# A change to a kernel

A Trainium2 kernel in raw Bass. Each change is traced through the code before it is run; then its result is given, and at the end why.

## The inputs

From the reference program:

~~~python
D_MODEL = 1024
BATCH = 1
SEQ = 2048
DEPTH = 2
GRID_W = 64
CTX_LEN = 256
D_MIX = D_MODEL
HEAD_DIM = 64
ATT_W = D_MIX // 2
N_HEADS = ATT_W // HEAD_DIM
N_KV_HEADS = 2
GQA_GROUP = N_HEADS // N_KV_HEADS
KV_W = N_KV_HEADS * HEAD_DIM
CONV_W = D_MIX // 4
FOUR_W = D_MIX - ATT_W - CONV_W
FOUR_HEADS = 4
FOUR_HEAD_DIM = FOUR_W // FOUR_HEADS
CONV_K = 31
WINDOW = 128
BLOCK = 128
ROPE_BASE = 10000.0
EPS = 1e-6
NEG_INF = -1e30
SPLITS = (ATT_W, KV_W, KV_W, ATT_W, CONV_W, CONV_W, CONV_W, FOUR_W, FOUR_W)
IN_W = ATT_W + 2 * KV_W + ATT_W + 3 * CONV_W + 2 * FOUR_W
DEPTH_2 = 1
D_INNER = 2 * D_MODEL
CONV_WIDTH = 4
LRU_WIDTH = D_INNER // 4
LRU_HEADS = 8
LRU_HEAD_DIM = LRU_WIDTH // LRU_HEADS
LRU_C = 8.0
HG_WIDTH = D_INNER // 4
HG_HEAD_DIM = 128
HG_HEADS = HG_WIDTH // HG_HEAD_DIM
HG_CHUNK = 64
SSD_WIDTH = D_INNER // 2
SSD_HEAD_DIM = 64
SSD_HEADS = SSD_WIDTH // SSD_HEAD_DIM
SSD_GROUPS = 2
SSD_STATE = 128
SSD_CHUNK = 128
N_IN = sum(SPLIT_SIZES)
def setup_inputs(seed=0):
    out = dict(first_inputs(seed))
    for name, value in second_inputs(seed + 1).items():
        if name != "x":
            out[name + "_2"] = value
    return out
def setup_inputs(seed=0):
    import zlib
    import numpy as np
    out = dict(_drawn_inputs(seed))
    spreads = {}
    factors = {'b_ada': 2.789,
     'norm_g': 8.0,
     'attn_sink': 8.0,
     'conv_b': 8.0,
     'conv_ln_g': 8.0,
     'conv_ln_b': 8.0,
     'b_four': 8.0,
     'ssd_conv_b_2': 2.704,
     'ssd_d_2': 8.0,
     'ssd_norm_w_2': 2.96}
    for name, (base, spread) in spreads.items():
        noise = np.random.default_rng([zlib.crc32(name.encode()), seed]).standard_normal(out[name].shape)
        drawn = base * np.exp(spread * noise) if base else spread * noise
        out[name] = __import__('jax').numpy.asarray(drawn.astype(out[name].dtype))
    for name, factor in factors.items():
        out[name] = (out[name] * factor).astype(out[name].dtype)
    return out
~~~

## The kernel

This version passes the check below. Parts that the changes do not touch are left out, as marked.

~~~python
from contextlib import ExitStack
import numpy as np
import concourse.bass as bass
import concourse.mybir as mybir
F32 = mybir.dt.float32
BF16 = mybir.dt.bfloat16
F32R = mybir.dt.float32r
I32 = mybir.dt.int32
ALU = mybir.AluOpType
ACT = mybir.ActivationFunctionType
AX = mybir.AxisListType
ds = bass.ds
# ... lines 13 to 18 left out
CH = 512
# ... lines 20 to 24 left out
NKV = 2
GQ = NH // NKV
# ... lines 27 to 32 left out
SW = 1024
SH = 16
SG = 2
# ... lines 36 to 38 left out
def wait(eng, sem, value):
    if not (isinstance(value, int) and value <= 0):
        eng.wait_ge(sem, value)
# ... lines 42 to 77 left out
def bcast(ap, n, axis=1):
    a = ap.unsqueeze(axis)
    shape = list(a.shape)
    shape[axis] = n
    return a.broadcast_to(shape)
def modulations(nc, name, sets, inputs):
# ... lines 84 to 89 left out
    with Stage(nc, name) as s:
# ... lines 91 to 98 left out
        turned, eye, done = s.sem("turned"), s.sem("eye"), s.sem("done")
# ... lines 100 to 134 left out
        def _(act):
# ... lines 136 to 140 left out
            for u in range(STEPS):
                if u < NU:
                    act.wait_ge(mm_done, u + 1)
                    wait(act, turned, u - 1)
# ... lines 145 to 151 left out
                if a is not None:
# ... lines 153 to 158 left out
                    nc.scalar.activation(rs[:, a % 2, 0:W], rs[:, a % 2, 0:W], ACT.Exp, scale=-0.5).then_inc(inverted, 1)
        @block.tensor
        def _(pe):
# ... lines 162 to 164 left out
            def turn(u):
# ... lines 166 to 173 left out
                tr.then_inc(turned, 1)
# ... lines 175 to 192 left out
        def _(dve):
# ... lines 194 to 205 left out
            def mods(m):
                cond, w, b, g, mod, gain, ncond = sets[m]
                dve.wait_ge(turned, (m + 1) * NC)
# ... lines 209 to 223 left out
def project(nc, name, h, N, w, runs, source, tables=None, taps4=None, glu=None, taps31=None):
# ... lines 225 to 237 left out
    with Stage(nc, name) as s:
# ... lines 239 to 266 left out
        swapped, turned, led, parted = s.sem("swapped"), s.sem("turned"), s.sem("led"), s.sem("parted")
# ... lines 268 to 271 left out
        def tiles(eng, body, ahead=None, only=None):
# ... lines 273 to 282 left out
            for r, (kind, count, out, scale) in enumerate(runs):
# ... lines 284 to 287 left out
                if only is None or group == only:
                    start = 0
                    if pairs or at == 0:
                        for q in range(min(2, count)):
                            tile(at, q, kind, q, out, n0 + q, scale, last=final and count == q + 1)
                        start = 1
                    end = pairs - (1 if final and count % 2 == 0 else 0)
                    if end > start:
                        with eng.Fori(start, end, 1) as i:
                            for q in range(2):
                                tile(i + at, q, kind, i * 2 + q, out, i * 2 + (n0 + q), scale)
                    if end < pairs and pairs > 1:
                        for q in range(2):
                            n = (pairs - 1) * 2 + q
                            tile(at + pairs - 1, q, kind, n, out, n0 + n, scale, last=q == 1)
                    if count % 2 and (at or count > 1):
                        tile(at + pairs, 0, kind, count - 1, out, n0 + count - 1, scale, last=True)
# ... lines 305 to 307 left out
        def _(sp):
# ... lines 309 to 320 left out
            def load(kind, it, q, n, out, nth, scale):
# ... lines 322 to 333 left out
        def _(pe):
# ... lines 335 to 349 left out
            def products(kind, it, q, n, out, nth, scale):
# ... lines 351 to 364 left out
        def _(act):
            def lead(it, q):
                if soon and isinstance(it, int) and (it, q) == (1, 0):
                    heads()
                act.wait_ge(w_in[q], it * 16 + 16)
                wait(act, mm_done, it * 2 + (q - 1))
                nc.scalar.activation(wp[:, q, 0], wt[:, q], ACT.Copy).then_inc(led, 1)
            def heads():
                for c in range(NCH):
                    for k in range(KT):
                        act.wait_ge(scaled, c * KT + k + 1)
                        nc.scalar.activation(h[:, 0, k, c * W:(c + 1) * W], xs[c % 2][:, k], ACT.Identity, bias=shift[:, k:k + 1]).then_inc(headed, 1)
            def empty(kind, it, q, n, out, nth, scale):
                t = it * 2 + q
                if isinstance(t, int) and t == 0 and not soon:
                    heads()
# ... lines 381 to 388 left out
                if kind == "decay":
# ... lines 390 to 392 left out
                    nc.scalar.activation(ob[:, q], ps[:, q, :N], ACT.Sigmoid, scale=-1.0)
                    e1 = ub[:, q, 0:N]
                    nc.scalar.activation(e1, ps[:, q, :N], ACT.Abs).then_inc(absd, 1)
                    for n, (fn, scale, bias) in enumerate(((ACT.Exp, -1.0, 0.0), (ACT.Ln, 1.0, 1.0))):
                        act.wait_ge(absd, nth * 3 + (n + 1))
                        nc.scalar.activation(e1, e1, fn, scale=scale, bias=bias).then_inc(absd, 1)
# ... lines 399 to 406 left out
                elif kind in ("conv", "conv_silu"):
                    nc.scalar.activation(ub[:, q, TAPS - 1:], ps[:, q, :N], ACT.Copy).then_inc(emptied, 1)
# ... lines 409 to 412 left out
                else:
                    if not (isinstance(it, int) and it <= kept):
                        act.wait_ge(stored[q], it * 16 - kept * 16)
                    nc.scalar.activation(ob[:, q], ps[:, q, :N], kind, scale=scale).then_inc(emptied, 1)
# ... lines 417 to 421 left out
        def _(dve):
# ... lines 423 to 441 left out
            def conv4(kind, it, q, n, out, nth, scale):
# ... lines 443 to 452 left out
            def decay(kind, it, q, n, out, nth, scale):
# ... lines 454 to 470 left out
            def multiply(kind, it, q, n, out, nth, scale):
# ... lines 472 to 485 left out
            def turn(kind, it, q, n, out, nth, scale):
# ... lines 487 to 489 left out
                for c in range(NCH):
                    cc = slice(c * W, (c + 1) * W)
                    m = nth * NCH + c
                    wait(dve, turned, m * 3 - 3)
                    nc.vector.stream_shuffle(rot[:, c % 2], ps[:, q, cc], swap).then_inc(swapped, 1)
                    stt(ob[:, q, cc], ps[:, q, cc], scale, cs[:, 0, cc], ALU.mult, ALU.mult).then_inc(turned, 1)
                    dve.wait_ge(swapped, m + 1)
                    stt(rot[:, c % 2], rot[:, c % 2], scale, cs[:, 1, cc], ALU.mult, ALU.mult).then_inc(turned, 1)
                    dve.wait_ge(turned, m * 3 + 2)
                    nc.vector.tensor_tensor(ob[:, q, cc], ob[:, q, cc], rot[:, c % 2], ALU.add).then_inc(turned, 1)
                dve.wait_ge(turned, nth * 3 * NCH + 3 * NCH)
# ... lines 501 to 505 left out
        def _(pool):
# ... lines 507 to 509 left out
            def store(kind, it, q, n, out, nth, scale):
# ... lines 511 to 530 left out
def context_keys(nc, name, N, source, wk_d, wv_d, k_out, v_out):
    x_d, row_d, gain, shift = source
    NT, KH = N // P, KT // 2
    with Stage(nc, name) as s:
# ... lines 535 to 564 left out
        def _(act):
            for i in range(2):
                act.wait_ge(w_in[i], 16)
                nc.scalar.activation(wp[:, i, 0], wt[:, i], ACT.Copy).then_inc(led, 1)
# ... lines 569 to 571 left out
            for i in range(2):
                act.wait_ge(mm_done, i + 1)
                nc.scalar.activation(ob[:, i], ps[:, i, 0:N], ACT.Copy).then_inc(emptied, 1)
# ... lines 575 to 601 left out
def attention(nc, name, N, q_d, kc_d, vc_d, sink_d, gate_d, out_d, k_d=None, v_d=None, mask_d=None):
# ... lines 603 to 617 left out
    with Stage(nc, name) as s:
# ... lines 619 to 629 left out
        psS, psT, psO = s.ps("S", [P, 2, 2 * CH]), s.ps("T", [P, 2, CH]), s.ps("O", [P, 2, CH])
# ... lines 631 to 635 left out
        turned, led, freed, summed, gated, signed = (
            s.sem(x) for x in ("turned", "led", "freed", "summed", "gated", "signed"))
# ... lines 638 to 686 left out
        def _(pool):
# ... lines 688 to 703 left out
            def widen(b):
                pool.wait_ge(inverted, b + 1)
                pool.wait_ge(qparted, 2 * min(b + 2, NB))
                wait(pool, turned, (b - 2) * TU + SPREAD + 1)
                pool.tensor_copy(wide[:, b % 2], bcast(rden[:, b % 2], HD, 2)).then_inc(widened, 1)
# ... lines 709 to 723 left out
        def _(pe):
# ... lines 725 to 740 left out
            def turn(b, u):
# ... lines 742 to 747 left out
                tr.then_inc(turned, 1)
# ... lines 749 to 759 left out
            def spread(b):
# ... lines 761 to 765 left out
                tr.then_inc(turned, 1)
# ... lines 767 to 779 left out
        def _(act):
            def key_heads(p):
                c0, c1 = cuts[p]
                act.wait_ge(k_in[p], 32)
                nc.scalar.activation(kA[:, :, c0:c1], kf[:, :, c0:c1], ACT.Copy).then_inc(kled, 1)
            def query_heads(b, half):
# ... lines 786 to 788 left out
                nc.scalar.activation(qs[:, b % 2, part], qf[:, b % 2, part], ACT.Copy).then_inc(qled, 1)
            def exps(b, hh):
                n = b * NH + hh
                act.wait_ge(maxed, n + 1)
                if hh == 0:
                    wait(act, turned, (b - 2) * TU + place(U - 1) + 1)
                nc.scalar.activation(prob[:, b % 2, hh], psS[:, n % 2, S0:S0 + NK], ACT.Exp, bias=nm[:, b % 2, hh:hh + 1], scale=-1.0,
# ... lines 796 to 799 left out
            def heads(b, u):
                n, m = b * TU + place(u), b * U + u
                act.wait_ge(turned, n + 1)
                wait(act, summed, m - 3)
                nc.scalar.activation(pT[:, m % 4, 0], psT[:, n % 2], ACT.Copy).then_inc(led, 1)
            def value_heads(g):
                act.wait_ge(v_in, 32 if win else 16)
                nc.scalar.activation(vs[:, :, 0, 2 * g * HD:(2 * g + 1) * HD], vf[:, :, g * HD:(g + 1) * HD], ACT.Copy).then_inc(vled, 1)
# ... lines 808 to 821 left out
            for t in range(STEPS):
                b, u = divmod(t, SL)
                if u < U and b < NB:
                    heads(b, u)
# ... lines 826 to 834 left out
        def _(dve):
# ... lines 836 to 840 left out
            def maxima(b, hh):
# ... lines 842 to 848 left out
                nc.vector.tensor_tensor_reduce(out=S, in0=S, in1=m, scale=1.0, scalar=nsink[:, 1, hh:hh + 1],
# ... lines 850 to 866 left out
            def scale_gate(b):
                n = b * TU + SPREAD
                dve.wait_ge(turned, n + 1)
# ... lines 870 to 913 left out
def fourier(nc, name, N, u_d, tab_d, headtab_d, wf_d, bf_d, gate_d, out_d):
# ... lines 915 to 926 left out
    with Stage(nc, name) as s:
# ... lines 928 to 946 left out
        NORM = 1.0 / np.sqrt(N * FH)
# ... lines 948 to 969 left out
        def _(dve):
# ... lines 971 to 978 left out
            add, sub, mul = ALU.add, ALU.subtract, ALU.mult
# ... lines 980 to 982 left out
            else:
# ... lines 984 to 1000 left out
                stt(gr[:, 2], t8[:, 2], r, d(0), mul, add)
                stt(gr[:, 6], t8[:, 2], -r, d(0), mul, add)
                stt(gi[:, 2], t8[:, 3], -r, d(2), mul, sub)
                stt(gi[:, 6], t8[:, 3], -r, d(2), mul, add).then_inc(bins, 1)
# ... lines 1005 to 1008 left out
                for pair in ((1, 3), (5, 7)):
                    for m in (1, 2, 3):
                        for k in pair:
                            co, si = float(np.cos(np.pi * m * k / 8)), float(np.sin(np.pi * m * k / 8))
                            step(stt(gr[:, k], pq[:, m - 1], co, t8[:, 8] if m == 1 else gr[:, k], mul, add))
                            s4 = int(round(np.sin(np.pi * k / 2)))
                            if m == 1:
                                step(stt(gi[:, k], pq[:, m + 2], -si, t8[:, 12], mul, sub if s4 > 0 else add))
                            else:
                                step(stt(gi[:, k], pq[:, m + 2], -si, gi[:, k], mul, add))
# ... lines 1019 to 1030 left out
            for c in range(NCH):
                for m in range(2):
# ... lines 1033 to 1036 left out
                    stt(ob[:, c % 2, m, :W], psW[:, k % 4, :W], bf[:, m:m + 1], gate[:, m, c * W:(c + 1) * W], add, mul).then_inc(gated, 1)
        @block.scalar
        def _(act):
            act.wait_ge(wdone, 1)
            for cs in range(2):
                for ct in range(2):
                    last = nc.scalar.activation(wcs[:, cs, ct], psW[:, 2 * cs + ct, 0:C2], ACT.Copy,
                                                scale=float(NORM if cs == 0 else -NORM))
# ... lines 1045 to 1087 left out
def tokens_conformer(nc, name, h, N, w, NW, outs, y, lg_d, lb_d, gate_d, out_d):
# ... lines 1089 to 1092 left out
    with Stage(nc, name) as s:
# ... lines 1094 to 1171 left out
        def _(act):
# ... lines 1173 to 1186 left out
            for k in range(KT):
                act.wait_ge(w_in[k % NWB], 16 * (k // NWB + 1))
                nc.scalar.activation(wp[:, 0, k], wt[:, k % NWB], ACT.Copy).then_inc(led, 1)
# ... lines 1190 to 1193 left out
            for t in range(max(NT, 3 * NCH + 2)):
                if t < NT:
# ... lines 1196 to 1198 left out
                    nc.scalar.activation(ob[:, t % 4], ps[:, t % 4, :NW], ACT.Copy).then_inc(emptied, 1)
# ... lines 1200 to 1234 left out
def project_out(nc, name, N, y_d, w_d, gate, x_d, KY, out_d, row_d=None, middle=None, base=None, last_gain=None, y_gain=None, later=None):
# ... lines 1236 to 1248 left out
    with Stage(nc, name) as s:
# ... lines 1250 to 1323 left out
        def _(act):
            def weights(u):
# ... lines 1326 to 1328 left out
                nc.scalar.activation(wp[:, u % NW, 0], wt[:, u % 2], ACT.Copy).then_inc(led, 1)
            def piece(c, p):
# ... lines 1331 to 1333 left out
                if y_gain is None:
                    nc.scalar.activation(y[:, c % 2, 0, p * KP:(p + 1) * KP], yr[:, m % 2], ACT.Copy).then_inc(yled, 1)
                    return
                for i in range(KP):
                    k = p * KP + i
                    ins = nc.scalar.activation(y[:, c % 2, 0, k], yr[:, m % 2, i], ACT.Copy, scale=y_gain[:, k:k + 1])
                ins.then_inc(yled, 1)
            def root(c):
# ... lines 1342 to 1347 left out
                nc.scalar.activation(rs[:], rs[:], ACT.Exp, scale=-0.5).then_inc(rooted if middle or last_gain else finished, 1)
            def root_again(c):
# ... lines 1350 to 1352 left out
                nc.scalar.activation(tm[:], tm[:], ACT.Exp, scale=-0.5).then_inc(rooted, 1)
# ... lines 1354 to 1472 left out
        def _(dve):
# ... lines 1474 to 1528 left out
            def modulation(j):
                dve.wait_ge(mw_in[j % NMW], 16 * (j // NMW + 1))
                dve.wait_ge(silued, m_n)
                for n in range(m_n):
                    wait(dve, dotted, j * m_n + n)
                    out = mw[:, j % NMW] if products is None else products[:]
                    nc.vector.tensor_tensor_reduce(out=out, in0=mw[:, j % NMW], in1=mc[:, n], scale=1.0, scalar=0.0,
# ... lines 1536 to 1573 left out
def tokens_lru(nc, name, h, N, w, NW, out, x_d, wa_d, ba_d, wx_d, bx_d, lam_d, gate_d, out_d):
# ... lines 1575 to 1578 left out
    with Stage(nc, name) as s:
        wt, wp = s.sb("w", [P, 2, NW]), s.sb("wp", [P, 2, KT, NW], F32R)
        ob = s.sb("ob", [P, 2, NW])
        A, R, I, T = (s.sb(n, [P, 2, HN]) for n in ("A", "R", "I", "T"))
# ... lines 1583 to 1646 left out
        def _(act):
            def empty(t):
# ... lines 1649 to 1651 left out
                nc.scalar.activation(ob[:, t % 2], ps[:, t % 4, :NW], ACT.Copy).then_inc(emptied, 1)
            def head(k):
                act.wait_ge(w_in[k % 2], 16 * (k // 2 + 1))
                nc.scalar.activation(wp[:, 0, k], wt[:, k % 2], ACT.Copy).then_inc(led, 1)
# ... lines 1656 to 1658 left out
            nc.scalar.activation(z[:, 0], z[:, 1], ACT.Exp, scale=-1.0).then_inc(small, 1)
# ... lines 1660 to 1662 left out
            for u in range(U):
# ... lines 1664 to 1671 left out
                nc.scalar.activation(T[:, q], R[:, q], ACT.Tanh, scale=dec[:, 1, k:k + 1])
                nc.scalar.activation(R[:, q], R[:, q], ACT.Exp, scale=dec[:, 0, k:k + 1]).then_inc(expd, 1)
# ... lines 1674 to 1744 left out
def mixers(nc, name, q_d, k_d, cum_d, kc_d, v_d, hgate_d, mask_d, hout_d,
           x_d, z_d, dt_d, bias_d, alog_d, skip_d, tri_d, neg_d, sel_d, rows_d, sout_d):
    N, H = SEQ, HGH
    C = N // P
# ... lines 1749 to 1752 left out
    SHG = SH // SG
    HP = SW // SH
# ... lines 1755 to 1757 left out
    with Stage(nc, name) as s:
        hq, hk = (s.sb(n, [P, 3, H, P]) for n in ("q", "k"))
        both = s.sb("cum", [P, 3 * 2 * H * P + P])
        hkc, hc = (both[:, 0:3 * 2 * H * P].rearrange("p (d w h t) -> p d w h t", d=3, w=2, h=H)[:, :, w] for w in range(2))
        X, S = s.sb("X", [P, 2, NX, H, P]), s.sb("S", [P, 2, H, P])
# ... lines 1763 to 1767 left out
        E, L = s.sb("E", [P, 4, GT, P]), s.sb("L", [P, 2, SHG, P])
        CB, Btok = s.sb("CB", [P, 2, P]), s.sb("Btok", [P, 2, P])
        xdt, xw = s.sb("xdt", [P, 2, SHG, HP]), s.sb("xw", [P, 2, SHG, HP])
        t1, xD, o = s.sb("t1", [P, GT, P]), s.sb("xD", [P, 2, GT, P]), s.sb("o", [P, 4, GT, P])
        sq, rs, state = s.sb("sq", [P, 2, GT, P]), s.sb("rs", [P, P]), s.sb("state", [P, SG, SHG, HP])
# ... lines 1773 to 1775 left out
        dt, dA, ctok, wdt, dec, tmp = (s.sb(n, [P, C, SH]) for n in ("dt", "dA", "ctok", "wdt", "dec", "tmp"))
# ... lines 1777 to 1781 left out
        psB, psX, psM, psY = (s.ps(n, [P, CH]) for n in ("psB", "psX", "psM", "psY"))
        const_in, dt_in, sel_in, mask_in, set_up, eye = (s.sem(n) for n in ("const_in", "dt_in", "sel_in", "mask_in", "set_up", "eye"))
        rounded, filled = s.sem("rounded"), s.sem("filled")
        turned_dt, small, dts, cums, rowsT, row_hi, row_nc, row_lo, row_set = (
            s.sem(n) for n in ("turned_dt", "small", "dts", "cums", "rowsT", "row_hi", "row_nc", "row_lo", "row_set"))
# ... lines 1787 to 1792 left out
        crossed, turned, spread, expd, moved, widened, xtimed, weighted, etimed = (
            s.sem(n) for n in ("crossed", "turned", "spread", "expd", "moved", "widened", "xtimed", "weighted", "etimed"))
        intered, scaled, skipped, yed, joined, mixed, gated, squared, summed, logged, rooted, normed = (
            s.sem(n) for n in ("intered", "scaled", "skipped", "yed", "joined", "mixed", "gated", "squared", "summed", "logged", "rooted", "normed"))
        updated, decayed, stated = (s.sem(n) for n in ("updated", "decayed", "stated"))
# ... lines 1798 to 1820 left out
        def _(sp):
# ... lines 1822 to 1833 left out
            def uload(u):
                c, g, r = u // 2, u % 2, u % 4
                wait(sp, gated, u - 3)
                wait(sp, updated, u - 3)
# ... lines 1838 to 1853 left out
            def eload(u):
# ... lines 1855 to 1857 left out
                for w in range(2):
                    src = rows_d[2, g * SHG:(g + 1) * SHG, at(c)].rearrange("(a w) t -> w a t", w=2)[w]
                    sp.dma_start(E[w * HP:(w + 1) * HP, r], src.unsqueeze(0).broadcast_to([HP, GT, P])).then_inc(e_in[r], 16)
# ... lines 1861 to 1892 left out
        def _(pool):
# ... lines 1894 to 1916 left out
            def widen(u, j):
                pool.wait_ge(moved, u + 1)
                pool.wait_ge(expd, 2 * u + j + 1)
                part = L[:, u % 2, 4 * j:4 * j + 4]
                tt(part, part, bcast(CB[:, u % 2], 4), ALU.mult).then_inc(widened, 1)
            def gate(u):
                pool.wait_ge(mixed, u + 1)
                tt(o[:, u % 4], o[:, u % 4], zb[:, u % 4], ALU.mult).then_inc(gated, 1)
            def store(u):
                c, g = u // 2, u % 2
                pool.wait_ge(normed, u + 1)
                pool.dma_start(sout_d[g * GT:(g + 1) * GT, :, at(c)].rearrange("a p t -> p a t"), o[:, u % 4]).then_inc(s_out[u % 4], 16)
            def hstore(c):
                pool.wait_ge(hscaled, c + 1)
                pool.dma_start(hout_d[:, :, at(c)].rearrange("h p t -> p h t"), ho[:, c % 2]).then_inc(h_out[c % 2], 16)
            for n in range(NM):
                product(0, n)
            for T in range(TICKS + 1):
                u, lv = unit(T), levels(T)
                back = unit(T - 1)
                ahead = lambda i: product(lv[i][0] + 1, lv[i][1]) if lv[i] and lv[i][0] + 1 < C else None
                if unit(T - 3) is not None:
                    store(unit(T - 3))
                if late(T - 1) is not None:
                    hstore(late(T - 1))
                ahead(0)
                if u is not None:
                    widen(u, 0)
                ahead(1)
                if back is not None:
                    gate(back)
                if u is not None:
                    widen(u, 1)
                ahead(2)
                ahead(3)
            for r in range(4):
                pool.wait_ge(s_out[r], 16 * (U // 4))
            for r in range(2):
                pool.wait_ge(h_out[r], 16 * (C // 2))
        @block.scalar
        def _(act):
            def hexps(c, n):
                q, d = c % 2, c % 3
                if n < LEVELS:
                    act.wait_ge(differed, c * LEVELS + n + 1)
                    x = X[:, q, n].rearrange("p h t -> p (h t)").rearrange("p (g b m) -> p g b m", b=2, m=P >> (n + 1))
                    k, w = (x[:, :, b, 0] if n == LEVELS - 1 else x[:, :, b] for b in range(2))
                    nc.scalar.activation(k, k, ACT.Exp, scale=-1.0)
                    nc.scalar.activation(w, w, ACT.Exp).then_inc(hexpd, 1)
                    return
                act.wait_ge(h_in[d], 64 * (c // 3 + 1))
                wait(act, houted, c - 1)
                nc.scalar.activation(X[:, q, LEVELS], hc[:, d], ACT.Exp).then_inc(hexpd, 1)
                for h in range(H):
                    ins = nc.scalar.activation(X[:, q, LEVELS + 1, h], hkc[:, d, h], ACT.Exp, scale=-1.0, bias=hc[:, d, h, P - 1:P])
                ins.then_inc(hexpd, 1)
                wait(act, hstated, c - 1)
                nc.scalar.activation(last[:, q], hc[:, d, :, P - 1], ACT.Exp).then_inc(hexpd, 1)
            def keys(c):
                act.wait_ge(kturned, c + 1)
                wait(act, hupdated, c)
                nc.scalar.copy(ktok[:], psK[:]).then_inc(kmoved, 1)
            def hsquare(c):
                act.wait_ge(hgated, c + 1)
                wait(act, hsummed, c)
                nc.scalar.activation(hsq[:].rearrange("p h t -> p (h t)"), psO[:], ACT.Square).then_inc(hsquared, 1)
            def hroot(c):
                act.wait_ge(hsummed, c + 1)
                wait(act, hscaled, c)
                nc.scalar.activation(hrs[:], psM[:, 3 * P:4 * P], ACT.Ln, bias=eps[:, 0:1]).then_inc(hlogged, 1)
                act.wait_ge(hlogged, c + 1)
                nc.scalar.activation(hrs[:], hrs[:], ACT.Exp, scale=-0.5).then_inc(hrooted, 1)
            def spreads(u):
                act.wait_ge(e_in[u % 4], 32 * (u // 4 + 1))
                nc.scalar.activation(E[:, u % 4], E[:, u % 4], ACT.Exp, scale=-1.0).then_inc(etimed, 1)
            def exps(u, j):
                act.wait_ge(spread, 2 * u + j + 1)
                wait(act, yed, u - 1)
                nc.scalar.activation(L[:, u % 2, 4 * j:4 * j + 4].rearrange("p h t -> p (h t)"), psB[:], ACT.Exp).then_inc(expd, 1)
            def moves(u):
                act.wait_ge(turned, u + 1)
                wait(act, widened, 2 * (u - 1))
# ... lines 1999 to 2004 stand in the diff
                wait(act, joined, u - 1)
                for a in range(GT):
                    ins = nc.scalar.activation(xD[:, u % 2, a], xs[:, u % 4, a], ACT.Copy, scale=skip[:, g * GT + a:g * GT + a + 1])
                ins.then_inc(skipped, 1)
            def square(u):
                act.wait_ge(gated, u + 1)
                wait(act, summed, u - 1)
                nc.scalar.activation(sq[:, u % 2], o[:, u % 4], ACT.Square).then_inc(squared, 1)
            def root(u):
                act.wait_ge(summed, u + 1)
                wait(act, normed, u)
                nc.scalar.activation(rs[:], psM[:, 2 * P:3 * P], ACT.Ln, bias=eps[:, 0:1]).then_inc(logged, 1)
                act.wait_ge(logged, u + 1)
                nc.scalar.activation(rs[:], rs[:], ACT.Exp, scale=-0.5).then_inc(rooted, 1)
            def row_heads(r):
                cc = slice(r * CH, (r + 1) * CH)
                act.wait_ge(rowsT, r + 1)
                act.wait_ge(filled, 3)
                nc.scalar.activation(A[0:SH, cc], (psY, psB)[r % 2][0:SH], ACT.Copy, scale=-1.0).then_inc(row_hi, 1)
            def row_rests(r):
                cc = slice(r * CH, (r + 1) * CH)
                act.wait_ge(row_lo, r + 1)
                nc.scalar.activation(A[32:32 + SH, cc], lrow[:, r % 2], ACT.Copy).then_inc(row_set, 1)
            nc.scalar.preload_act_table_set("natural_log_exp_and_others")
            for n in range(3):
                hexps(0, n)
            act.wait_ge(const_in, 80)
            nc.scalar.activation(alog[:], alog[:], ACT.Exp).then_inc(small, 1)
            act.wait_ge(dts, 1)
            nc.scalar.activation(tmp[:], dt[:], ACT.Abs).then_inc(small, 1)
            act.wait_ge(small, 2)
            nc.scalar.activation(tmp[:], tmp[:], ACT.Exp, scale=-1.0).then_inc(small, 1)
            act.wait_ge(small, 3)
            nc.scalar.activation(tmp[:], tmp[:], ACT.Ln, bias=1.0).then_inc(small, 1)
            for n in range(3, LEVELS + 1):
                hexps(0, n)
            act.wait_ge(sel_in, 32)
            for b in range(2):
                nc.scalar.activation(Bm[:, b].rearrange("r q t -> r (q t)"), L[0:ROWS].rearrange("p a h t -> p (a h t)"), ACT.Copy).then_inc(filled, 1)
            nc.scalar.activation(A[:].rearrange("r (b t) -> r b t", b=4), bcast(xdt[0:ROWS, 0].rearrange("p h e -> p (h e)"), 4), ACT.Copy).then_inc(filled, 1)
            act.wait_ge(eye, 2)
            nc.scalar.activation(identR[:], ident[:], ACT.Copy)
            nc.scalar.activation(negR[:], neg[:], ACT.Copy).then_inc(rounded, 1)
            act.wait_ge(set_up, 6)
            act.wait_ge(filled, 3)
            for T in range(TICKS + 1):
                u, lv = unit(T), levels(T)
                back = unit(T - 1)
                ahead = lambda i: hexps(lv[i][0] + 1, lv[i][1]) if lv[i] and lv[i][0] + 1 < C else None
                if T == 0:
                    act.wait_ge(dts, 5)
                    nc.scalar.activation(wdt[:], wdt[:], ACT.Exp).then_inc(small, 1)
                    nc.scalar.activation(dec[:].rearrange("p c h -> p (c h)"), psM[:, 0:C * SH], ACT.Exp).then_inc(small, 1)
                    row_heads(0)
                    row_heads(1)
                if T == 1:
                    row_heads(2)
                    row_heads(3)
                if u is not None:
                    spreads(u)
# ... lines 2065 to 2070 stand in the diff
                    exps(u, 1)
                ahead(1)
                if T < 2:
                    row_rests(2 * T + 1)
                if tail(T) is not None:
                    hsquare(tail(T))
                if T % 2 == 1 and T < 2 * C:
                    keys(T // 2)
                if u is not None:
                    skips(u)
                if back is not None:
                    square(back)
                ahead(2)
                if unit(T - 2) is not None:
                    root(unit(T - 2))
                if late(T) is not None:
                    hroot(late(T))
                ahead(3)
        @block.vector
        def _(dve):
            ts, tt, stt = nc.vector.tensor_scalar, nc.vector.tensor_tensor, nc.vector.scalar_tensor_tensor
            mul, add, sub = ALU.mult, ALU.add, ALU.subtract
            def difference(c, n):
                if n >= LEVELS:
                    return
                q, d = c % 2, c % 3
                if n == 0:
                    dve.wait_ge(h_in[d], 64 * (c // 3 + 1))
                    wait(dve, houted, c - 1)
                m, size = P >> (n + 1), H * P
                terms = both[:, d * 2 * size:d * 2 * size + 2 * (size + m)].rearrange("p (b s) -> p b s", b=2)[:, :, 0:size]
                terms = terms.rearrange("p b (g r) -> p b g r", r=2 * m)[:, :, :, 0:m].rearrange("p b g m -> p g b m")
                edge = both[:, (d * 2 + 1) * size:(d * 2 + 2) * size].rearrange("p (g r) -> p g r", r=2 * m)[:, :, m - 1:m]
                x = X[:, q, n].rearrange("p h t -> p (h t)").rearrange("p (g b m) -> p g b m", b=2, m=m)
                tt(x, terms, edge.unsqueeze(3).broadcast_to([P, size // (2 * m), 2, m]), sub).then_inc(differed, 1)
            def pick(c, n):
                dve.wait_ge(levelled, c * NM + n + 1)
                wait(dve, houted, c - 1)
                wait(dve, picked, c * NM + n)
                if n < LEVELS:
                    chosen = queries(bcast(mask[:, n], H), n)
                    nc.vector.copy_predicated(queries(S[:, c % 2], n), chosen, scores(n)).then_inc(picked, 1)
                    return
                nc.vector.copy_predicated(S[:, c % 2], bcast(mask[:, n], H), psL[:, n % 2].rearrange("p (h t) -> p h t", h=H)).then_inc(picked, 1)
            def hgates(c):
                dve.wait_ge(houted, c + 1)
                dve.wait_ge(hg_in[c % 2], 16 * (c // 2 + 1))
                wait(dve, h_out[c % 2], 16 * (c // 2))
                tt(ho[:, c % 2], psO[:].rearrange("p (h t) -> p h t", h=H), hgate[:, c % 2], mul).then_inc(hgated, 1)
            def hupdate(c):
                dve.wait_ge(hupdated, c + 1)
                dve.wait_ge(hexpd, (c + 1) * NE)
                wait(dve, hstated, c)
                for h in range(H):
                    ins = stt(hstate[:, c % 2, h], hstate[:, 1 - c % 2, h], last[:, c % 2, h:h + 1], psK[:, h * P:(h + 1) * P], mul, add)
                ins.then_inc(hstated, 1)
            def hscale(c):
                dve.wait_ge(hrooted, c + 1)
                tt(ho[:, c % 2], ho[:, c % 2], bcast(hrs[:], H), mul).then_inc(hscaled, 1)
            def heads(t, u):
                return t[:, u // 2, u % 2 * SHG:(u % 2 + 1) * SHG]
            def xtimes(u):
                dve.wait_ge(turned, u + 1)
# ... lines 2134 to 2141 stand in the diff
                wait(dve, s_out[u % 4], 16 * (u // 4))
                y = o[:, u % 4]
                tt(y, psY[:].rearrange("p (a t) -> p a t", a=GT), xD[:, u % 2], add).then_inc(joined, 1)
                dve.wait_ge(joined, u + 1)
                tt(y, y, t1[:], add).then_inc(mixed, 1)
            def scale(u):
                dve.wait_ge(intered, u + 1)
                dve.wait_ge(etimed, u + 1)
                wait(dve, mixed, u)
                tt(t1[:], psY[:].rearrange("p (a t) -> p a t", a=GT), E[:, u % 4], mul).then_inc(scaled, 1)
            def norm(u):
                dve.wait_ge(rooted, u + 1)
                tt(o[:, u % 4], o[:, u % 4], bcast(rs[:], GT), mul).then_inc(normed, 1)
            def advance(u):
                g = u % 2
                dve.wait_ge(intered, u + 1)
                wait(dve, stated, u - 1)
                tt(state[:, g], state[:, g], bcast(heads(dec, u), HP, 2), mul).then_inc(decayed, 1)
                dve.wait_ge(decayed, u + 1)
                dve.wait_ge(updated, u + 1)
                tt(state[:, g], state[:, g], psX[:].rearrange("p (h e) -> p h e", h=SHG), add).then_inc(stated, 1)
            def row_full(r):
                dve.wait_ge(row_hi, r + 1)
                if r >= 2:
                    dve.wait_ge(row_set, r - 1)
                    dve.wait_ge(row_out[r - 2], 48)
                cc = slice(r * CH, (r + 1) * CH)
                ts(nrow[:, r % 2], (psY, psB)[r % 2][0:SH], -1.0, None, mul).then_inc(row_nc, 1)
                dve.wait_ge(row_nc, r + 1)
                tt(lrow[:, r % 2], nrow[:, r % 2], A[0:SH, cc].bitcast(F32), sub).then_inc(row_lo, 1)
            nc.vector.memset(S[:], 0.0).then_inc(set_up, 1)
            nc.vector.memset(hstate[:], 0.0).then_inc(set_up, 1)
            nc.vector.memset(state[:], 0.0).then_inc(set_up, 1)
            nc.vector.memset(ones[:], 1.0).then_inc(set_up, 1)
            nc.vector.memset(mean[:], 1.0 / (GT * P)).then_inc(set_up, 1)
            nc.vector.memset(eps[:], EPS).then_inc(set_up, 1)
            for n in range(3):
                difference(0, n)
            dve.wait_ge(const_in, 80)
            dve.wait_ge(turned_dt, 1)
            tt(dt[:], psX[:, 0:C * SH].rearrange("p (c h) -> p c h", h=SH), bcast(bias[:], C), add).then_inc(dts, 1)
            for n in range(3, LEVELS):
                difference(0, n)
            dve.wait_ge(dts, 1)
            dve.wait_ge(small, 4)
            stt(dt[:], dt[:], 0.0, tmp[:], ALU.max, add).then_inc(dts, 1)
            dve.wait_ge(dts, 2)
            stt(dA[:], dt[:], -1.0, bcast(alog[:], C), mul, mul).then_inc(dts, 1)
            dve.wait_ge(set_up, 6)
            dve.wait_ge(mask_in, 16)
            dve.wait_ge(cums, 1)
            nc.vector.tensor_copy(ctok[:].rearrange("p c h -> p (c h)"), psX[:, C * SH:2 * C * SH]).then_inc(dts, 1)
            dve.wait_ge(dts, 4)
            tt(wdt[:].rearrange("p c h -> p (c h)"), psM[:, 0:C * SH], ctok[:].rearrange("p c h -> p (c h)"), sub).then_inc(dts, 1)
            for T in range(TICKS + 1):
                u, lv = unit(T), levels(T)
                back = unit(T - 1)
                def hg(i):
                    if lv[i]:
                        c, n = lv[i]
                        pick(c, n)
                        if c + 1 < C:
                            difference(c + 1, n)
                hg(0)
                if T < 2:
                    row_full(2 * T)
                if T == 0:
                    dve.wait_ge(small, 5)
                    tt(wdt[:], wdt[:], dt[:], mul).then_inc(dts, 1)
                    dve.wait_ge(dts, 6)
                    dve.wait_ge(small, 6)
                if tail(T) is not None:
                    hgates(tail(T))
                    hupdate(tail(T))
                if u is not None:
                    xtimes(u)
                hg(1)
                if T < 2:
                    row_full(2 * T + 1)
                if back is not None:
                    join(back)
                hg(2)
                if u is not None:
                    scale(u)
                    advance(u)
                hg(3)
                if unit(T - 2) is not None:
                    norm(unit(T - 2))
                if late(T) is not None:
                    hscale(late(T))
        @block.tensor
        def _(pe):
            mm = nc.tensor.matmul
            def level(c, n):
                q, d = c % 2, c % 3
                if n < LEVELS:
                    pe.wait_ge(hmult, c * NM + n + 1)
                else:
                    pe.wait_ge(h_in[d], 64 * (c // 3 + 1))
                wait(pe, picked, c * NM + n - 1)
                for h in range(H):
                    if n < LEVELS:
                        ins = mm(scores(n)[:, h], X[:, q, n, h], queries(X[:, q, n], n)[:, h], start=True, stop=True)
                    else:
                        ins = mm(psL[:, n % 2, h * P:(h + 1) * P], hk[:, d, h], hq[:, d, h], start=True, stop=True)
                ins.then_inc(levelled, 1)
            def keys(c):
                pe.wait_ge(hexpd, c * NE + LEVELS + 2)
                wait(pe, hstated, c)
                for h in range(H):
                    ins = nc.tensor.transpose(psK[:, h * P:(h + 1) * P], X[:, c % 2, LEVELS + 1, h], ident[:])
                ins.then_inc(kturned, 1)
            def output(c):
                q = c % 2
                pe.wait_ge(picked, (c + 1) * NM)
                pe.wait_ge(hmult, (c + 1) * NM)
                pe.wait_ge(v_in[q], 16 * (c // 2 + 1))
                wait(pe, hstated, c)
                wait(pe, hsquared, c)
                for h in range(H):
                    out = psO[:, h * P:(h + 1) * P]
                    mm(out, v[:, q, h * P:(h + 1) * P], S[:, q, h], start=True, stop=False)
                    ins = mm(out, hstate[:, 1 - q, h], X[:, q, LEVELS, h], start=False, stop=True)
                ins.then_inc(houted, 1)
                pe.wait_ge(kmoved, c + 1)
                for h in range(H):
                    ins = mm(psK[:, h * P:(h + 1) * P], ktok[:, h * P:(h + 1) * P], v[:, q, h * P:(h + 1) * P], start=True, stop=True)
                ins.then_inc(hupdated, 1)
            def turn(u):
                r = u % 4
                pe.wait_ge(u_in[r], 64 * (u // 4 + 1))
                wait(pe, moved, u)
                if u >= 3:
                    pe.wait_ge(logged, u - 2)
                if late(u + LAG - 1) is not None:
                    pe.wait_ge(hlogged, late(u + LAG - 1) + 1)
                mm(psM[:, 0:P], Bt[:, r], Ct[:, r], start=True, stop=True)
                nc.tensor.transpose(psM[:, P:2 * P], Bt[:, r], ident[:])
                wait(pe, stated, u)
                for a in range(GT):
                    ins = nc.tensor.transpose(psX[:, a * P:(a + 1) * P], xs[:, r, a], ident[:])
                ins.then_inc(turned, 1)
            def exponents(u, j):
                c, g = u // 2, u % 2
                pe.wait_ge(b_in[c % 2], 16 * (c // 2 + 1))
                wait(pe, expd, 2 * u + j)
                mm(psB[:], A[:, at(c)], Bm[:, c % 2, 2 * g + j], start=True, stop=False)
                mm(psB[:], identR[:], bcast(negR[:], 4), start=False, stop=True).then_inc(spread, 1)
            def inside(u):
                pe.wait_ge(widened, 2 * u + 2)
                pe.wait_ge(xtimed, u + 1)
                pe.wait_ge(scaled, u + 1)
                for h in range(SHG):
                    rows = slice(h % 2 * HP, h % 2 * HP + HP)
                    ins = mm(psY[rows, h // 2 * P:(h // 2 + 1) * P], xdt[:, u % 2, h], L[:, u % 2, h], start=True, stop=True)
                ins.then_inc(yed, 1)
            def between(u):
                wait(pe, joined, u)
                wait(pe, stated, u - 1)
                for a in range(GT):
# ... lines 2302 to 2307 stand in the diff
            def total(u):
                pe.wait_ge(squared, u + 1)
                for a in range(GT):
                    ins = mm(psM[:, 2 * P:3 * P], mean[:], sq[:, u % 2, a], start=(a == 0), stop=(a == GT - 1))
                ins.then_inc(summed, 1)
            def htotal(c):
                pe.wait_ge(hsquared, c + 1)
                for h in range(H):
                    ins = mm(psM[:, 3 * P:4 * P], mean[:], hsq[:, h], start=(h == 0), stop=(h == H - 1))
                ins.then_inc(hsummed, 1)
            def rows(r):
                if r >= 2:
                    pe.wait_ge(row_nc, r - 1)
                for i in range(4):
                    ins = nc.tensor.transpose((psY, psB)[r % 2][0:SH, i * P:(i + 1) * P], ctok[:, 4 * r + i], ident[:])
                ins.then_inc(rowsT, 1)
            pe.wait_ge(eye, 2)
            pe.wait_ge(dt_in, 16)
            for c in range(C):
                ins = nc.tensor.transpose(psX[:, c * SH:(c + 1) * SH], dtT[:, c * P:(c + 1) * P], ident[0:SH, 0:SH])
            ins.then_inc(turned_dt, 1)
            pe.wait_ge(set_up, 6)
            pe.wait_ge(const_in, 80)
            pe.wait_ge(dts, 3)
            mm(psX[:, C * SH:2 * C * SH], tri[:], dA[:].rearrange("p c h -> p (c h)"), start=True, stop=True)
            mm(psM[:, 0:C * SH], ones[:], dA[:].rearrange("p c h -> p (c h)"), start=True, stop=True).then_inc(cums, 1)
            for T in range(TICKS + 1):
                u, lv = unit(T), levels(T)
                back = unit(T - 1)
                if lv[0]:
                    level(*lv[0])
                if T < 2:
                    if T == 0:
                        pe.wait_ge(dts, 4)
                    rows(2 * T)
                    rows(2 * T + 1)
                if T == 1:
                    pe.wait_ge(small, 6)
                    pe.wait_ge(rounded, 1)
                if tail(T) is not None:
                    output(tail(T))
                if u is not None:
                    if u == 0:
                        pe.wait_ge(row_nc, 4)
                        pe.wait_ge(row_set, 4)
                    turn(u)
                    exponents(u, 0)
                if lv[1]:
                    level(*lv[1])
                if T % 2 == 1 and T < 2 * C:
                    keys(T // 2)
                if back is not None:
                    inside(back)
                if lv[2]:
                    level(*lv[2])
                if u is not None:
                    exponents(u, 1)
                if u is not None:
                    pe.wait_ge(moved, u + 1)
                if unit(T - 2) is not None:
                    wait(pe, logged, unit(T - 2))
                if T >= 3:
                    wait(pe, hlogged, min(T // 2 - 1, C))
                if late(T) is not None:
                    htotal(late(T))
                if unit(T - 2) is not None:
                    total(unit(T - 2))
                if u is not None:
                    between(u)
                    update(u)
                if lv[3]:
                    level(*lv[3])
def load_constants(nc, loads, one, zeros):
    with Stage(nc, "init") as s:
        z = s.sb("z", [P, P])
        loaded, zeroed, padded = s.sem("loaded"), s.sem("zeroed"), s.sem("padded")
        block = s.block()
        @block.vector
        def _(dve):
            nc.vector.memset(one, 1.0)
# ... lines 2388 to 2397 left out
def program(nc, t, out):
# ... lines 2399 to 2401 left out
    with ExitStack() as keep:
# ... lines 2403 to 2418 left out
        for l in range(DEPTH):
# ... lines 2420 to 2422 left out
            for part in ("c", ""):
# ... lines 2424 to 2430 left out
                with ExitStack() as mixer:
                    cy = mixer.enter_context(nc.sbuf_tensor(f"cy{n}", [P, 2, N], F32))
                    with nc.sbuf_tensor(f"h{n}", [P, 2, KT, N], F32R) as h:
                        q, u = dram(f"q{n}", [4, P, N]), dram(f"u{n}", [N // P, P, 2 * P])
                        gates, y = dram(f"gates{n}", [8, P, N]), dram(f"y{n}", [8, P, N])
                        turn = ACT.Copy if part else "rope"
# ... lines 2437 to 2450 left out
                fourier(nc, f"four{n}", N, u, t[f"fourier{N}"], t["heads"], t["w_four"][l], t["b_four"][l], gates[6:8], y[6:8])
# ... lines 2452 to 2464 left out
        with nc.sbuf_tensor("h_2", [P, 2, KT, SEQ], F32R) as h:
            project(nc, "in_2", h, SEQ, t["w_in_2"], [("conv", 4, ax, 1.0), ("conv_silu", 12, xbc, 1.0), ("decay", 4, (hk, hcum, hkc), 1.0),
                                                      (ACT.Silu, 20, gates, 1.0), (ACT.Copy, 1, dt, 1.0)],
# ... lines 2468 to 2484 left out
    before, after = np.where(r >= q, 0.0, -NEG), np.where(r <= q, 0.0, -NEG)
# ... lines 2486 to 2532 left out
def head_order():
    heads = [g * GQ + j for j in range(GQ) for g in range(NKV)]
    return np.concatenate([np.arange(h * HD, (h + 1) * HD) for h in heads])
def layout(a):
# ... lines 2537 to 2543 left out
    t = {
# ... lines 2545 to 2556 left out
        "rope": rope_tables(), "window": window_masks(), "heads": head_table(),
# ... lines 2558 to 2588 left out
~~~

## The check

Each version is built for the chip and then run in the instruction-level simulator with its race detector on. The run must end, and the outputs must be finite and agree with the reference within bounds. A version can fail by a data race, a semaphore race, a deadlock, NaN or inf, wrong values, a read of memory that it has not written, or a refusal by the build. The simulator fills memory that was never written with NaN and refuses most reads of bytes that still belong to an earlier tile.

## Change 1, to the kernel above

~~~diff
--- before.py
+++ after.py
@@ -1999,6 +1999,15 @@
                 nc.scalar.copy(CB[:, u % 2], psM[:, 0:P])
                 wait(act, updated, u - 1)
                 nc.scalar.copy(Btok[:, u % 2], psM[:, P:2 * P]).then_inc(moved, 1)
+            def weigh(u):
+                c, g = u // 2, u % 2
+                act.wait_ge(xtimed, u + 1)
+                act.wait_ge(dts, 6)
+                wait(act, updated, u - 1)
+                for h in range(SHG):
+                    n = g * SHG + h
+                    ins = nc.scalar.activation(xw[:, u % 2, h], psX[:, h * HP:(h + 1) * HP], ACT.Copy, scale=wdt[:, c, n:n + 1])
+                ins.then_inc(weighted, 1)
             def skips(u):
                 g = u % 2
                 act.wait_ge(u_in[u % 4], 64 * (u // 4 + 1))
@@ -2065,6 +2074,8 @@
                     exps(u, 0)
                     moves(u)
                 ahead(0)
+                if u is not None:
+                    weigh(u)
                 if T < 2:
                     row_rests(2 * T)
                 if u is not None:
@@ -2134,8 +2145,6 @@
                 x = psX[:].rearrange("p (h e) -> p h e", h=SHG)
                 wait(dve, yed, u - 1)
                 tt(xdt[:, u % 2], x, bcast(heads(dt, u), HP, 2), mul).then_inc(xtimed, 1)
-                wait(dve, updated, u - 1)
-                tt(xw[:, u % 2], x, bcast(heads(wdt, u), HP, 2), mul).then_inc(weighted, 1)
             def join(u):
                 dve.wait_ge(yed, u + 1)
                 dve.wait_ge(skipped, u + 1)
@@ -2302,6 +2311,7 @@
                     ins = mm(psY[:, a * P:(a + 1) * P], state[:, u % 2, 2 * a:2 * a + 2].rearrange("p h e -> p (h e)"), Ct[:, u % 4], start=True, stop=True)
                 ins.then_inc(intered, 1)
             def update(u):
+                pe.wait_ge(xtimed, u + 1)
                 pe.wait_ge(weighted, u + 1)
                 pe.wait_ge(moved, u + 1)
                 mm(psX[:], Btok[:, u % 2], xw[:, u % 2].rearrange("p h e -> p (h e)"), start=True, stop=True).then_inc(updated, 1)
~~~

### Trace

1. Hunks in order.
 - Scalar, new `weigh(u)`: waits on `xtimed`, `dts`, `updated`; reads PSUM `psX` and SBUF `wdt`; writes `xw[:, u % 2]` in eight pieces; increments `weighted`.
 - Scalar loop: `weigh(u)` goes between `ahead(0)` and `row_rests(2 * T)`, after `moves(u)`.
 - Vector `xtimes`: loses `wait(dve, updated, u - 1)` and the `xw` multiply with its `weighted` increment.
 - Tensor `update`: gains `pe.wait_ge(xtimed, u + 1)` before the `weighted` wait.

2. Shapes and values. SG = 2, SH = 16, SW = 1024, so SHG = 8 and HP = 64. `psX` is `[P, CH]` with CH = 512, which is 2 KiB of fp32, one whole bank. For h = 0 the input is columns 0:64, for h = 7 columns 448:512; the output `xw[:, u % 2, h]` is `[P, 64]`. The scale is `wdt[:, c, n:n + 1]`, `[P, 1]`, with n = g*8 + h. For u = 5: c = 2, g = 1, n runs 8 to 15. The old code took `heads(wdt, 5)`, which is `t[:, 2, 8:16]`. The product is the same per element, so no index has slipped.

3. Operand legality. The Trainium skill's ScalarE page gives `func(scale * in + bias)` with a `[128,1]` pointer scale, and PSUM is a permitted source for that engine. `wdt` is allocated with the fp32-default form and the output goes to SBUF, so no narrow PSUM write arises. Copy is named as filler present in every table set, so the preloaded set holds.

4. Is `wdt` final when the scalar engine reads it? Increments of `dts`, all on vector: bias add 1, softplus sum 2, `dA` 3, `ctok` 4, subtraction 5, and at T == 0 `tt(wdt[:], wdt[:], dt[:], mul).then_inc(dts, 1)` 6. The multiply itself waits `small` 5, the scalar Exp of `wdt`. `act.wait_ge(dts, 6)` therefore names exactly the last writer. No later printed line writes `wdt`.

5. Is `psX` valid and unshared during `weigh`? `turn(u)` transposes into it and increments `turned`; `xtimes(u)` waits `turned` u + 1, reads it, and increments `xtimed`. `weigh` waits `xtimed` u + 1, so the vector read is complete before the scalar read starts: two engines reading one bank at once would be a collision, and this wait excludes it. The next writer is `update(u)`, which waits `weighted` u + 1. The next vector access is `advance(u)`, behind `updated` u + 1. The next `turn(u + 1)` waits `stated` u + 1, from that `advance`. The chain turn, xtimes, weigh, update, advance, turn is fully ordered.

6. Does one increment on the eighth activation cover the first seven? The scalar queue is strict FIFO and the pieces are pipelined in order on one engine; the increment is attached to the last write. The `update` matmul then sees all 512 columns.

7. `xw` slot reuse. `xw[:, u % 2]` was last read by `update(u - 2)`. `wait(act, updated, u - 1)`: for u = 0 and 1 it is skipped (values -1 and 0), and both slots are fresh; for u = 2 it asks for 1, which `update(0)` gives; for u = 31 it asks for 30, `update(29)`. This is the exact boundary and it is right.

8. What else did the removed vector wait protect? It stood before the `xw` write only. `xdt` has its own `wait(dve, yed, u - 1)`: `inside(u - 2)` was its last reader. Moreover `advance(u - 1)` has already waited `updated` u on the same queue, so vector was past that value anyway.

9. Does `weighted` keep a single source? The vector increment is gone and the scalar one comes once per unit, so after unit u it is u + 1. `update(u)` waits u + 1. No other printed line increments it.

10. Deadlock, first units. Does `weigh` wait on something that needs a later scalar instruction? `turn(0)` needs `row_nc` 4 and `row_set` 4, whose last steps are `row_full(3)` and `row_rests(3)` at T = 1. The definition of `unit` is left out. However, `xtimes` precedes `row_full(2 * T + 1)` on vector in a tick, so with unit 0 at T = 0 or 1 the version before would have blocked; unit 0 lies at T of at least 2. There the `row_rests` calls after `weigh` no longer run, so the new position cannot block them.

11. Deadlock, a middle tick. Before `xtimes(u)` vector runs `hg(0)`, then `hgates` and `hupdate` of the tail. `pick` needs `level(lv[0])`, the first tensor work of the tick, which needs `hmult`; those products are made a chunk ahead on the pool queue. `difference(c + 1, ...)` precedes `hexps` at `ahead(0)`, which is already before `weigh`.

12. The tail: `output(c)` needs `kmoved` c + 1, from scalar `keys(c)` at T = 2c + 1. On tensor, `output` comes before `keys` in a tick, so `tail` must give c at a later tick than 2c + 1; scalar has then passed `keys(c)` in an earlier iteration. `hsquared` c comes from the previous chunk's `hsquare`, also earlier. `hupdate`'s `hexpd` count is met by chunk c's exponentials, issued a chunk ahead.

13. Next `turn(u)`: `moved` u is `moves(u - 1)`; `logged` u - 2 is `root(u - 3)`, run one tick ago; `stated` u is `advance(u - 1)`. `xtimes` also needs `yed` u - 1, from `inside(u - 2)` in the previous tick, whose `widened` and `scaled` inputs are older still. Nothing before `xtimed` u + 1 needs `exps(u, 1)`, `skips(u)` or `square(back)` of the present tick, which are among the scalar work now behind `weigh`. The cycle looked for is absent.

14. In the other direction, `update(u)` on tensor waits `weighted`; scalar reaches `weigh(u)` after `moves(u)`, which asks for `turned` u + 1 and `widened` 2(u - 1), both produced without `update(u)`. In the last unit, u = 31, the same values occur with no successor. The extra `xtimed` wait in `update` is implied by `weighted` and adds no edge.

15. Weighing. The riskiest new access is the scalar read of `psX` beside the vector read of the same bank; `act.wait_ge(xtimed, u + 1)` closes it, and `pe.wait_ge(weighted, u + 1)` closes its far end. The slot count, `wdt` readiness and queue order all hold. What remains is the unseen `unit`, `tail` and `late`, whose order is pinned by the printed waits. The forecast is that this version passes.

Verdict before the run: it passes the check (chance of passing: 93 in 100).

### Result

The version passed the check.

## Why change 1 passed

A near version failed with a data race:

~~~text
PsumBankConflict: PSUM bank conflict (core 0): Activation READ(mix_psX) and the earlier DVE READ(mix_psX) both use PSUM bank 5, partitions 0-31, and nothing orders them: the earlier instruction is DVE instruction #2471 and engine Activation is only synchronized with DVE instructions through #2465.
Prior Instruction I-28338 : DVE TensorTensor wait:S[mix_turned]>=1 out=[dt.float32@mix_xdt_set:[[1024, 128], [1, 512]]] in=[dt.float32@mix_psX_set:[[512, 128], [1, 512]], dt.float32@mix_dt_set:[[256, 128], [1, 8], [0, 64]]] op=AluOpType.mult  update:S[mix_xtimed]++1
[cut]
~~~

From that version to this one:

~~~diff
--- before.py
+++ after.py
@@ -2002,5 +2002,5 @@
             def weigh(u):
                 c, g = u // 2, u % 2
-                act.wait_ge(turned, u + 1)
+                act.wait_ge(xtimed, u + 1)
                 act.wait_ge(dts, 6)
                 wait(act, updated, u - 1)
~~~

The move makes `psX` a bank read by two engines. In `xtimes(u)` the vector engine reads it to form `xdt`; in `weigh(u)` the scalar engine reads it to form `xw`. The data for both reads is in place as soon as `turn(u)` increments `turned`.

`act.wait_ge(xtimed, u + 1)` keeps the reads apart, because `xtimed` is incremented by the vector read itself. The near version had `act.wait_ge(turned, u + 1)` in its place, which only proves that the transposes are done. Its message names Activation READ(mix_psX) against the earlier DVE READ(mix_psX), instruction I-28338, whose `wait:S[mix_turned]>=1` and `update:S[mix_xtimed]++1` identify it as `xtimes(0)`. Activation was synchronized with DVE only through #2465, short of #2471. `act.wait_ge(dts, 6)` did not cover that read.

The rule comes from the message and from the Trainium skill's PSUM page, which agree: two engines may not use one bank and quadrant at once, reads against reads included. In the kernel before the change both reads were on the vector engine, so no pair of engines met. At the far end `pe.wait_ge(weighted, u + 1)` holds `update(u)` back until `weigh(u)` has read the bank.

On a chip. No chip run of this version is shown, and a pass in the simulator leaves that open.

The trace in hindsight. The forecast was right. Step 5 decided it: it named the read of one bank by two engines as the hazard and the `xtimed` wait as its closure, which the near run confirms.

Recounted: eight pieces of 64 columns fill the 512 of `psX`; `dts` reaches 6 at the last write of `wdt`; `updated` 30 comes from `update(29)`; there are 32 units. Step 14 leaves out the `updated` u - 1 wait in `moves`, which `update(u - 2)` meets, so its conclusion stands.



Steps 10 to 13 rested partly on `unit`, `tail`, `late` and `levels`, which are left out, and step 3 on an unprinted default dtype. The pass settles the doubt about deadlock in the simulator.

To carry over. When one of two readers of a PSUM bank and quadrant moves to another engine, check that it waits for the other reader's completion, or the other for its completion, and not merely for the producer's, since reads against reads also conflict; then check that the bank's next writer waits for the moved reader.
